# A change to a kernel

A Trainium2 kernel in Tile. Each change is traced through the code before it is run; then its result is given, and at the end why.

## The inputs

From the reference program:

~~~python
D_MODEL = 1024
BATCH = 1
SEQ = 512
DEPTH = 2
HEAD_DIM = 64
GRID_W = 64
RMS_EPS = 1e-6
NEG = -1e30
A_PATTERNS = ((128, 1), (512, 4), (2048, 16))
A_GROUPS = 3
A_HEADS = 4
A_W = A_GROUPS * A_HEADS * HEAD_DIM
A_OUT = A_HEADS * HEAD_DIM
B_HEADS = 8
B_W = B_HEADS * HEAD_DIM
B_WIN_ROWS = 8
B_WIN_COLS = 16
B_QCOLS = 16
B_KCOLS = 32
C_Q_HEADS = 8
C_KV_HEADS = 2
C_QW = C_Q_HEADS * HEAD_DIM
C_KVW = C_KV_HEADS * HEAD_DIM
C_QBLOCK = 128
ROPE_THETA = 10000.0
ROPE_AXIS_DIM = HEAD_DIM // 2
T5_BUCKETS = 32
T5_MAX_DIST = 1024
N_BRANCH = 3
GATE_W = N_BRANCH * D_MODEL
IN_SIZES = (A_W, A_W, A_W, B_W, B_W, B_W, C_QW, C_KVW, C_KVW, GATE_W)
IN_W = sum(IN_SIZES)
D_FF = math.ceil(8 * D_MODEL / 3 / 256) * 256
kernel_name = "hybrid_dilated_natten_gqa_gated_encoder"
_drawn_inputs = setup_inputs
def setup_inputs(seed: int = 0) -> dict:
    key = jax.random.key(seed)
    ks = jax.random.split(key, 14)
    f32 = jnp.float32
    nrm = lambda k, shape, s: jax.random.normal(k, shape, f32) * s
    return {
        "x": nrm(ks[0], (BATCH, SEQ, D_MODEL), 1.0),
        "rel_bias_table": nrm(ks[1], (T5_BUCKETS, A_GROUPS * A_HEADS), 0.3),
        "norm1": 1.0 + nrm(ks[2], (DEPTH, D_MODEL), 0.05),
        "w_in": nrm(ks[3], (DEPTH, D_MODEL, IN_W), D_MODEL ** -0.5),
        "qk_gain": 1.0 + nrm(ks[4], (DEPTH, 6, HEAD_DIM), 0.05),
        "nat_rpb": nrm(ks[5], (DEPTH, B_HEADS, 2 * B_WIN_ROWS - 1, 2 * B_WIN_COLS - 1), 0.3),
        "w_br_a": nrm(ks[6], (DEPTH, A_OUT, D_MODEL), A_OUT ** -0.5),
        "w_br_b": nrm(ks[7], (DEPTH, B_W, D_MODEL), B_W ** -0.5),
        "w_br_c": nrm(ks[8], (DEPTH, C_QW, D_MODEL), C_QW ** -0.5),
        "w_o": nrm(ks[9], (DEPTH, D_MODEL, D_MODEL), D_MODEL ** -0.5),
        "norm2": 1.0 + nrm(ks[10], (DEPTH, D_MODEL), 0.05),
        "w_up": nrm(ks[11], (DEPTH, D_MODEL, 2 * D_FF), D_MODEL ** -0.5),
        "w_down": nrm(ks[12], (DEPTH, D_FF, D_MODEL), D_FF ** -0.5),
    }
def setup_inputs(seed=0):
    import zlib
    import numpy as np
    out = dict(_drawn_inputs(seed))
    spreads = {}
    factors = {'norm1': 3.735, 'qk_gain': 4.637}
    for name, (base, spread) in spreads.items():
        noise = np.random.default_rng([zlib.crc32(name.encode()), seed]).standard_normal(out[name].shape)
        drawn = base * np.exp(spread * noise) if base else spread * noise
        out[name] = __import__('jax').numpy.asarray(drawn.astype(out[name].dtype))
    for name, factor in factors.items():
        out[name] = (out[name] * factor).astype(out[name].dtype)
    return out
~~~

## The kernel

This version passes the check below. Parts that the changes do not touch are left out, as marked.

~~~python
import math
from contextlib import ExitStack
import numpy as np
import concourse.bass as bass
import concourse.tile as tile
from concourse import mybir
from concourse._compat import with_exitstack
from concourse.masks import make_identity
FT = mybir.dt.float32
FR = mybir.dt.float32r
AF = mybir.ActivationFunctionType
OP = mybir.AluOpType
AX = mybir.AxisListType
S, D, HD = 512, 1024, 64
IN_W, D_FF = 7680, 2816
KT = D // 128
NEG = -1.0e30
EPS = 1e-6
EXT = (384, 256, 256)
EXT_OFF = (0, 384, 640)
EXT_W = 896
RPB = 15 * 31
PAD = 16
RPB_L = PAD + 8 * RPB + PAD
SLOTS = (12, 14, 9, 6, 3, 5)
ORDER = """
q0 kv Kd0 q1 c0 c1 Qd0 c2 Qd1 t5 c3 Qb0 c4 Vd0 Vd1 c5 Vn t5o d0 d1 c6 c7 Kd1 rpb Qb1 d2 d3 Kn Qn Kb0 n0 n1 Vb0 n2 n3
b0 b1 mrg b2 . Kb1 Vb1 b3 b4 gc3 gc1 ga3 b5 ga0 gc0 ga2 b6 b7 gc2 gb3 gb2 gb0 ga1 gb1
"""
def t5_bucket(rel):
    half, max_exact, max_dist = 16, 8, 1024
    n = np.abs(rel)
    nf = np.maximum(n, 1).astype(np.float32)
    large = max_exact + (np.log(nf / np.float32(max_exact)) / np.float32(math.log(max_dist / max_exact))
                         * np.float32(half - max_exact)).astype(np.int32)
    large = np.minimum(large, half - 1)
    return np.where(rel > 0, half, 0) + np.where(n < max_exact, n, large)
def constants():
    onehot = np.zeros((33, EXT_W), np.float32)
    for g, (rate, centre, reach, step) in enumerate(((1, 191, 64, 1), (4, 127, 64, 1), (4, 127, 124, 4))):
        for i in range(EXT[g]):
            d = i - centre
            if abs(d) <= reach and d % step == 0:
                onehot[int(t5_bucket(np.array(d * rate))), EXT_OFF[g] + i] = 1.0
            else:
                onehot[32, EXT_OFF[g] + i] = NEG
    pos = np.arange(S)
# ... lines 48 to 50 left out
    ac = (t % 64).astype(np.float32)[:, None] * inv[None, :]
    cr, sr, cc, sc = np.cos(ar), np.sin(ar), np.cos(ac), np.sin(ac)
    rope = np.stack([np.concatenate([cr, cr, cc, cc], 1), np.concatenate([-sr, sr, -sc, sc], 1)], 0)
    rope = np.ascontiguousarray(rope.reshape(2, 4, 128, 64).transpose(2, 0, 1, 3)).astype(np.float32)
    cbi, ii, cq, ck = np.meshgrid(np.arange(2), np.arange(4), np.arange(8), np.arange(8), indexing="ij")
# ... lines 56 to 67 left out
def trunk_kernel(ctx: ExitStack, tc: tile.TileContext, x_in, rel_bias_table, norm1, w_in, qk_gain, nat_rpb,
# ... lines 69 to 71 left out
    const = ctx.enter_context(tc.tile_pool(name="const", bufs=1))
    hpool = ctx.enter_context(tc.tile_pool(name="hpool", bufs=1))
    rows = ctx.enter_context(tc.tile_pool(name="rows", bufs=1))
    wts = ctx.enter_context(tc.tile_pool(name="wts", bufs=1))
    work = ctx.enter_context(tc.tile_pool(name="work", bufs=1))
    psum = ctx.enter_context(tc.tile_pool(name="psum", bufs=2, space=bass.MemoryType.PSUM))
    dram = ctx.enter_context(tc.tile_pool(name="dram", bufs=1, space=bass.MemoryType.DRAM))
    BANKS = {'mm': 3, 'S': 2, 'T': 2, 'O': 1}
    N_H, N_L, N_O, N_W, N_P, N_Z = SLOTS
    def hi_tile(name):
        return rows.tile([128, 512], FR, name=name, tag="ah", bufs=N_H)
    def lo_tile(name):
        return rows.tile([128, 512], FR, name=name, tag="al", bufs=N_L)
    def f_tile(name):
        return rows.tile([128, 512], FT, name=name, tag="o32", bufs=N_O)
    def bank(tag, name):
        return psum.tile([128, 512], FT, name=name, tag=tag, bufs=BANKS[tag])
    def f(ap):
        return ap.bitcast(FT)
    def act(out, in_, func=AF.Copy, **kw):
        return nc.scalar.activation(out, in_, func, **kw)
    def tt(out, a, b, op, eng=None):
        return (eng or nc.vector).tensor_tensor(out, a, b, op=op)
    def stt(out, a, s, b, op0, op1):
        return nc.vector.scalar_tensor_tensor(out, a, s, b, op0=op0, op1=op1)
    def mm(o, l, r, start, stop, **kw):
        return nc.tensor.matmul(o, l, r, start=start, stop=stop, **kw)
    def pos_rows(a, i, c, n):
        return bass.AP(tensor=a.tensor, offset=a.offset + 8 * i * D + c, ap=[[64 * D, 8], [D, 8], [1, n]])
    ident = const.tile([128, 128], FT, name="ident")
    make_identity(nc, ident)
    turn = const.tile([128, 128], FT, name="turn")
    act(turn[:, 0:64], ident[:, 64:128])
    act(turn[:, 64:128], ident[:, 0:64])
    ones = const.tile([128, 2], FT, name="ones")
    nc.vector.memset(ones, 1.0)
    ones_r = const.tile([128, 128], FR, name="ones_r")
    act(ones_r, ones[:, :1].to_broadcast([128, 128]))
    zeros = const.tile([40, 1], FT, name="zeros")
    nc.vector.memset(zeros, 0.0)
    mhalf = const.tile([128, 8], FT, name="mhalf")
    nc.vector.memset(mhalf, -0.5)
    xs = dram.tile([128, KT, 512], FT, name="xs")
    ext_s = dram.tile([12, EXT_W], FT, name="ext_s")
    ext_d = dram.tile([128, 4 * EXT_W], FT, name="ext_d")
    rpb_d = dram.tile([128, RPB_L], FT, name="rpb_d", bufs=2)
    gains = const.tile([128, 2, 2, KT], FT, name="gains")
    qkg = const.tile([128, 2, 6], FT, name="qkg")
    grow = const.tile([16, 2, 128], FT, name="grow")
    qrow = const.tile([12, 2, 64], FT, name="qrow")
    xr = [work.tile([128, D], FT, name="xr", tag="p", bufs=N_P) for _ in range(4)]
    def load_rows(t):
        for i in range(2):
            nc.sync.dma_start(xr[t][64 * i:64 * i + 64], pos_rows(x_in, 2 * t + i, 0, D))
# ... lines 126 to 128 left out
    natc = const.tile([128, 2, 256], FT, name="natc")
    sel = const.tile([40, 2, 2, 128], FR, name="sel")
    W2 = 4 * EXT_W
    def skew(off, steps, n):
        return bass.AP(tensor=ext_d.tensor, offset=ext_d.offset + off, ap=[list(s) for s in steps] + [[1, n]])
    bias_d = dram.tile([128, 4, 2, 128], FT, name="bias_d")
    def split(x, hi, lo, scale=None):
        if scale is None:
            act(hi, x)
            tt(lo, x, f(hi), OP.subtract)
        else:
            act(hi, x, scale=scale)
            stt(lo, x, scale, f(hi), OP.mult, OP.subtract)
    eng = {"lo": (nc.vector,), "n": 0}
    def convert(raw, nk):
        res = []
        for k in range(0, nk, 2):
            n = min(2, nk - k)
            hi = wts.tile([128, 2, 256], FR, name="whi", tag="whi", bufs=N_W)
            lo = wts.tile([128, 2, 256], FR, name="wlo", tag="wlo", bufs=N_W)
            act(hi[:, :n], raw[:, k:k + n])
            eng["n"] += 1
            tt(lo[:, :n], raw[:, k:k + n], f(hi[:, :n]), OP.subtract, eng["lo"][eng["n"] % len(eng["lo"])])
            for i in range(n):
                res.append((hi[:, i], lo[:, i]))
        return res
    def chunk(nk, fill):
        raw = wts.tile([128, 4, 256], FT, name="raw", tag="raw", bufs=2)
        fill(raw)
        return convert(raw, nk)
    def wblock(src, c0, nrow=D, r0=0):
        res = []
        for k in range(0, nrow // 128, 4):
            n = min(4, nrow // 128 - k)
            def fill(raw):
                r = r0 + k * 128
                nc.sync.dma_start(raw[:, :n], src[r:r + n * 128, c0:c0 + 256].rearrange("(k p) c -> p k c", p=128))
            res += chunk(n, fill)
        return res
    def feature_major(banks, blk, his, los):
        last = len(blk) - 1
        for m, ps in enumerate(banks):
            cs = slice(128 * m, 128 * m + 128)
            for i, (wh, wl) in enumerate(blk):
                mm(ps, wh[:, cs], his[i], i == 0, False)
                mm(ps, wh[:, cs], los[i], False, False)
                mm(ps, wl[:, cs], his[i], False, i == last)
    def token_major(banks, blk, his, los, groups=((0, 1), (2, 3))):
        last = len(blk) - 1
        for ts in groups:
            for i, (wh, wl) in enumerate(blk):
                for t in ts:
                    ps, lh, ll = banks[t // 2][:, t % 2], his(t, i), los(t, i)
                    mm(ps, lh, wh, i == 0 and t % 2 == 0, False, skip_group_check=True)
                    mm(ps, lh, wl, False, False, skip_group_check=True)
                    mm(ps, ll, wh, False, i == last, skip_group_check=True)
    def norm(xt, l, which, first=None):
        hh = hpool.tile([128, KT, 512], FR, name="hh", tag="hh")
        hl = hpool.tile([128, KT, 512], FR, name="hl", tag="hl")
        if first:
            sums = first(hh, hl)
        else:
            for k in range(KT):
                split(xt[k], hh[:, k], hl[:, k], gains[:, which, l, k:k + 1])
# ... lines 193 to 195 left out
        ms = work.tile([128, 8], FT, name="ms", tag="ms", bufs=2)
        rs = work.tile([128, 8], FT, name="rs", tag="rsx", bufs=2)
        rb = work.tile([128, 512], FT, name="rb", tag="rb", bufs=1)
        def by_position():
            dg, dh, dl = [work.tile([128, 4, 128], dt, name=n, tag="w2", bufs=3)
                          for n, dt in (("dg", FT), ("dh", FR), ("dl", FR))]
            tt(dg, ident.unsqueeze(1).to_broadcast([128, 4, 128]), rs[:, :4].unsqueeze(2).to_broadcast([128, 4, 128]),
               OP.mult)
            split(dg, dh, dl)
            ps = bank("T", "rb")
            mm(ps, ones_r, dh.rearrange("p t c -> p (t c)"), True, False)
            mm(ps, ones_r, dl.rearrange("p t c -> p (t c)"), False, True)
            act(rb, ps)
        if first:
# ... lines 210 to 214 left out
            for t in range(4):
                mm(pc[:, t:t + 1], rb[:1, t:512:4], ones[:1, :1], True, True)
            nc.vector.tensor_copy(rs[:, 4:], pc[:, :4])
            tt(ms[:, 4:], rs[:, 4:], rs[:, 4:], OP.mult)
# ... lines 219 to 221 left out
        acc = work.tile([128, 512], FT, name="acc", tag="w2", bufs=3)
        for k in range(KT):
            if k == 0:
                act(acc, xt[0], AF.Square)
            else:
                s = work.tile([128, 512], FT, name="s", tag="w2", bufs=3)
# ... lines 228 to 230 left out
        for t in range(4):
            mm(pc[:, t:t + 1], acc[:, t * 128:t * 128 + 128], ones[:, :1], True, True)
            if which == 0:
                mm(pc[:, 4 + t:5 + t], acc[:, t:512:4], ones[:, :1], True, True)
        n = 8 if which == 0 else 4
        nc.vector.tensor_scalar(ms[:, :n], pc[:, :n], 1.0 / D, EPS, op0=OP.mult, op1=OP.add)
        tt(rs[:, :n], ms[:, :n], mhalf[:, :n], OP.pow, nc.gpsimd)
# ... lines 238 to 241 left out
    def o_pos(t):
        return lambda h, k: h[:, k, 128 * t:128 * t + 128]
    def o_dil(t):
        return lambda h, k: h[:, k, t:512:4]
    def rows_first(a):
        return a.rearrange("p (i r c) -> p r i c", i=8, r=8)
    def cols_last(a):
        return a.rearrange("p (r i c) -> p r i c", r=8, i=8)
    def whole(a):
        return a
    def t5_bias():
        tbl = const.tile([33, 12], FT, name="tbl")
        nc.gpsimd.memset(tbl, 1.0)
        nc.sync.dma_start(tbl[:32], rel_bias_table)
        oneh = work.tile([33, EXT_W], FT, name="oneh", tag="p", bufs=N_P)
        nc.sync.dma_start(oneh, c_onehot)
        self32 = work.tile([40, 2, 2, 128], FT, name="self32", tag="sq", bufs=1)
        nc.sync.dma_start(self32, c_sel)
        act(sel, self32)
        ev = work.tile([12, EXT_W], FT, name="ev", tag="p", bufs=N_P)
        for c in range(0, EXT_W, 448):
            ps = bank("T", "evp")
            mm(ps[:12, :448], tbl, oneh[:, c:c + 448], True, True)
            act(ev[:, c:c + 448], ps[:12, :448])
        nc.sync.dma_start(ext_s, ev)
        dst = ext_d.rearrange("p (h w) -> p h w", h=4)
        for g in range(3):
            src = bass.AP(tensor=ext_s.tensor, offset=ext_s.offset + 4 * g * EXT_W + EXT_OFF[g],
                          ap=[[0, 128], [EXT_W, 4], [1, EXT[g]]])
            nc.sync.dma_start(dst[:, :, EXT_OFF[g]:EXT_OFF[g] + EXT[g]], src)
        nc.sync.dma_start(natc, c_nat)
        brs = []
# ... lines 274 to 283 left out
    def t5_order(brs):
        for hp, br in enumerate(brs):
            bd = f_tile("bd").rearrange("p (h g m) -> p h g m", h=2, g=2)
            for hh in range(2):
                for g in range(2):
                    act(bd[:, hh, g].rearrange("p (i r e) -> p i r e", i=8, r=8),
                        br[:, hh, g].rearrange("p (r i e) -> p i r e", r=8, i=8))
            nc.sync.dma_start(bias_d[:, 2 * hp:2 * hp + 2], bd)
    def layer(l, xt, last, first):
        W = w_in[l]
        def columns(segs):
            res = []
            for k in range(0, KT, 4):
                def fill(raw, k=k):
                    o = 0
                    for c0, n in segs:
                        nc.sync.dma_start(raw[:, :, o:o + n],
                                          W[128 * k:128 * k + 512, c0:c0 + n].rearrange("(k p) c -> p k c", p=128))
                        o += n
                res += chunk(4, fill)
            return res
        def q_cols(i):
            return [(3840 + 256 * e + 128 * i, 128) for e in range(2)]
# ... lines 307 to 310 left out
        def heads(a):
            return a.rearrange("p (t h d) -> p t h d", t=2, d=64)
        def headnorm(src, nh, eps, rp=None, regroup=False):
            n = 2 * nh * 64
            z = work.tile([128, 512], FT, name="z", tag="z", bufs=N_Z)[:, :n]
            act(z.rearrange("p (t c) -> p t c", t=2), src)
            sq = work.tile([128, 512], FT, name="sq", tag="sq", bufs=1)[:, :n]
            act(sq, z, AF.Square)
            ss = work.tile([128, 8], FT, name="ss", tag="st", bufs=16)[:, :2 * nh]
# ... lines 320 to 322 left out
            rs = work.tile([128, 8], FT, name="rs", tag="st", bufs=16)[:, :2 * nh]
# ... lines 324 to 326 left out
            if rp is not None:
                gc, gs = rp
                zc = work.tile([128, 512], FT, name="zc", tag="sq", bufs=1)[:, :n]
                tt(heads(zc), heads(z), gc.unsqueeze(2).to_broadcast([128, 2, nh, 64]), OP.mult, nc.gpsimd)
                z2 = work.tile([128, 512], FT, name="z2", tag="z", bufs=N_Z)[:, :n]
                for t in range(2):
                    c = slice(t * n // 2, (t + 1) * n // 2)
                    zv = z[:, c].rearrange("p (h x f d) -> p h x f d", h=nh, x=2, f=2)
                    z2v = z2[:, c].rearrange("p (h x f d) -> p h x f d", h=nh, x=2, f=2)
# ... lines 336 to 339 left out
                if regroup:
                    for t in range(2):
                        c = slice(t * n // 2, (t + 1) * n // 2)
                        tt(z[:, c].rearrange("p (j e d) -> p e j d", j=2, e=2),
                           z2[:, c].rearrange("p (e j d) -> p e j d", j=2, e=2),
                           zc[:, c].rearrange("p (e j d) -> p e j d", j=2, e=2), OP.add)
                else:
                    tt(z, z2, zc, OP.add)
            return z.rearrange("p (t c) -> p t c", t=2)
        def pair_T(zs, p, order):
            ps = bank("mm", "qkT")
            for t in range(4):
                z = zs[t // 2][:, t % 2, 128 * p:128 * p + 128]
                if order == "turned" and t == 3:
                    nc.tensor.transpose(ps.rearrange("p (a b) -> p a b", b=64)[:, 0:8:7], z, turn)
                else:
                    o = 128 * t + (64 if order == "turned" else 0)
                    nc.tensor.transpose(ps[:, o:o + 128], z, ident)
            return ps
        def stage(ps, g, order):
            t = work.tile([128, 512], FT, name="t", tag="w2", bufs=3)
            sc = g if g is not None else 1.0
            if order == "rows_turned":
                act(cols_last(t)[:, 1:8], rows_first(ps)[:, 0:7], scale=sc)
                act(cols_last(t)[:, 0], rows_first(ps)[:, 7], scale=sc)
            elif order == "rows":
                act(cols_last(t), rows_first(ps), scale=sc)
            else:
                act(t, ps, scale=sc)
            return t
        def finish_q(ps, g, order):
            t = stage(ps, g, order)
            res = []
            for e in range(2):
                q = hi_tile("q")
                a, b = slice(64 * e, 64 * e + 64), slice(64 - 64 * e, 128 - 64 * e)
                nc.vector.tensor_copy(q[a], t[a])
                tt(q[b], t[a], f(q[a]), OP.subtract)
                res.append(q)
            return res
        def finish_k(ps, g, order):
            t = stage(ps, g, order)
            kl = hi_tile("kl")
            res = []
            for e in range(2):
                k = lo_tile("k")
                a, b = slice(64 * e, 64 * e + 64), slice(64 - 64 * e, 128 - 64 * e)
                nc.vector.tensor_copy(k[a], t[a])
                act(k[b], t[a])
                tt(kl[a], t[a], f(k[a]), OP.subtract)
                res.append((k, kl))
            return res
        def finish_v(src, nh, r, v=None, p0=0):
            if v is None:
                v = lo_tile("v")
            n = nh // 2
            vv = v.rearrange("p (r q d) -> p r q d", q=4, d=64)[:, p0:p0 + n]
            s4 = src.rearrange("p (r e d) -> p r e d", e=2, d=64)
            if r is None:
                act(vv[:, :, 0:4:3], s4)
                tt(vv[:, :, 1:3], s4, f(vv[:, :, 0:4:3]), OP.subtract)
            else:
                act(vv[:, :, 0:4:3], s4, scale=r)
                for j in range(n):
                    stt(vv[:, j, 1:3], s4[:, j], r, f(vv[:, j, 0:4:3]), OP.mult, OP.subtract)
            return v
        def project(blk, order, post):
            banks = [bank("mm", "z").rearrange("p (t c) -> p t c", t=2) for _ in range(2)]
            token_major(banks, blk, lambda t, i: order(t)(hh, i), lambda t, i: order(t)(hl, i))
            return [post(2 * tp, banks[tp]) for tp in range(2)]
        late = []
        def settle():
            while late:
                late.pop(0)()
        def keys(segs, order, o0, gain, mode, out):
            zs = project(columns(segs), order, lambda t, ps: headnorm(ps, 4, ms[:, o0 + t:o0 + t + 2]))
            settle()
            def finish():
                for p in range(2):
                    out["k"] += finish_k(pair_T(zs, p, None), gain, mode)
            late.append(finish)
        def queries(segs, order, o0, gain, turned, mode, out):
            zs = project(columns(segs), order, lambda t, ps: headnorm(ps, 4, ms[:, o0 + t:o0 + t + 2]))
            settle()
            def finish():
                for p in range(2):
                    out["q"] += finish_q(pair_T(zs, p, turned), gain, mode)
            late.append(finish)
        def by_head(v):
            return [a.rearrange("p (h e) -> p h e", e=128) for a in v]
        def values(segs, order, o0, out):
            out["v"] = by_head(sum(project(columns(segs), order, lambda t, ps: [
                finish_v(ps[:, j], 4, rs[:, o0 + t + j:o0 + t + j + 1]) for j in range(2)]), []))
            settle()
        def values_natural(segs, out):
            v = [lo_tile("v") for _ in range(4)]
            vps = [bank("mm", "vT") for _ in range(2)]
            feature_major(vps, columns(segs), hhs, hls)
            settle()
            vts = []
            for p, ps in enumerate(vps):
                vt = work.tile([128, 512], FT, name="vt", tag="z", bufs=N_Z)
                tt(cols_last(vt), rows_first(ps), rows_first(rb), OP.mult)
                vts.append(vt)
            def finish():
                for p, vt in enumerate(vts):
                    pt = bank("mm", "vtp")
                    for t in range(4):
                        nc.tensor.transpose(pt[:, 128 * t:128 * t + 128], vt[:, 128 * t:128 * t + 128], ident)
                    for t in range(4):
                        finish_v(pt[:, 128 * t:128 * t + 128], 2, None, v[t], p)
            late.append(finish)
            out["v"] = by_head(v)
        def new_unit():
            return {"q": [], "k": []}
        def score(o, q, k, e, qs, ksl):
            kd, kl = k
            a = slice(64 * e, 64 * e + 64)
            mm(o, q[:, qs], ksl(kd), True, False)
            mm(o, q[a, qs], ksl(kl[a]), False, True)
        def merge_o(ps, e, dst, view_in, view_out):
            a, b = slice(64 * e, 64 * e + 64), slice(64 - 64 * e, 128 - 64 * e)
            sh = work.tile([128, 512], FT, name="sh", tag="sh", bufs=2)
            act(sh[a], ps[b])
            nc.vector.tensor_copy(view_out(dst[a]), view_in(ps[a]))
            tt(view_out(dst[a]), view_out(dst[a]), view_in(sh[a]), OP.add, nc.gpsimd)
        def soft_tile(sc, sp, bias, nm, den, t):
            nc.vector.tensor_tensor_reduce(sc, sp, bias, -1.0, 3.0e38, OP.add, OP.min, nm[:, t:t + 1])
            act(sc, sc, AF.Exp, bias=nm[:, t:t + 1], scale=-1.0, accum_out=den[:, t:t + 1])
        def new_stats():
            return [work.tile([128, 4], FT, name=n, tag="st", bufs=16) for n in ("nm", "den")]
        def scale_p(p, r):
            tt(p, p, r.to_broadcast([128, p.shape[1]]), OP.mult, nc.gpsimd)
        def evac_p(tp, n):
            ph = work.tile([128, 512], FR, name="ph", tag="ph", bufs=3)
            pl = work.tile([128, 512], FR, name="pl", tag="pl", bufs=2)
            split(tp[:, :n], ph[:, :n], pl[:, :n])
            return ph, pl
        def head_w(q, k, v, hv, e, bias, dst, view_in, view_out, stats=None):
            sc = work.tile([128, 4, 256], FT, name="sc", tag="p", bufs=N_P)
            nm, den = stats or new_stats()
            for half in range(2):
                sp = bank("S", "sp")
                for j in range(2):
                    t = 2 * half + j
                    if t:
                        ksl = lambda kt: kt[:, 128 * t - 128:128 * t + 128]
                    else:
                        ksl = lambda kt: kt.rearrange("p (a b) -> p a b", b=128)[:, 0:4:3]
                    score(sp[:, 256 * j:256 * j + 256], q, k, e, slice(128 * t, 128 * t + 128), ksl)
                for j in range(2):
                    t = 2 * half + j
                    soft_tile(sc[:, t], sp[:, 256 * j:256 * j + 256], bias[:, 0 if t else 1], nm, den, t)
            if stats is None:
                r = work.tile([128, 4], FT, name="r", tag="st", bufs=16)
                nc.vector.reciprocal(r, den)
                for t in range(4):
                    scale_p(sc[:, t], r[:, t:t + 1])
            ops = bank("O", "ops")
            spans = ((0, 192), (64, 320), (192, 448), (320, 512))
            for half in range(2):
                tp = bank("T", "tp")
                if half == 0:
                    parts = ((0, sc[64:128, 0, 0:128]), (64, sc[:, 1, 0:128]), (192, sc[:, 1, 128:]), (320, sc[:, 2, 0:128]))
                else:
                    parts = ((0, sc[:, 2, 128:]), (128, sc[:, 3, 0:128]), (256, sc[:, 3, 128:]), (384, sc[0:64, 0, 128:]))
                for o, src in parts:
                    n = src.shape[0]
                    idt = ident if n == 128 else (ident[64:128, 64:128] if half == 0 else ident[0:64, 0:64])
                    nc.tensor.transpose(tp[:, o:o + n], src, idt)
                ph, pl = evac_p(tp, 448)
                at = 0
                for j in range(2):
                    kb = 2 * half + j
                    a, b = spans[kb]
                    n = b - a
                    mm(ops[:, a:b], v[kb][:, hv], ph[:, at:at + n], kb == 0, False, skip_group_check=True)
                    mm(ops[:, a:b], v[kb][:, hv], pl[:, at:at + n], False, kb == 3, skip_group_check=True)
                    at += n
            merge_o(ops, e, dst, view_in, view_out)
        def head_d(u, e, bias, dst, stats):
            sc = work.tile([128, 4, 256], FT, name="sc", tag="p", bufs=N_P)
            nm, den = stats
            for half in range(2):
                sp = bank("S", "sp")
                for j in range(2):
                    cs = slice(128 * (2 * half + j), 128 * (2 * half + j) + 128)
                    for g in range(2):
                        o = 256 * j + 128 * g
                        score(sp[:, o:o + 128], u["q"][2 * g + e], u["k"][2 * g + e], e, cs, lambda kt: kt[:, cs])
                for j in range(2):
                    t = 2 * half + j
                    soft_tile(sc[:, t], sp[:, 256 * j:256 * j + 256], bias, nm, den, t)
            ops = bank("O", "ops")
            for g in range(2):
                tp = bank("T", "tp")
                for t in range(4):
                    nc.tensor.transpose(tp[:, 128 * t:128 * t + 128], sc[:, t, 128 * g:128 * g + 128], ident)
                ph, pl = evac_p(tp, 512)
                for t in range(4):
                    cs = slice(128 * t, 128 * t + 128)
                    mm(ops[:, cs], u["v"][t][:, 2 * g + e], ph[:, cs], g == 0 and t == 0, False, skip_group_check=True)
                    mm(ops[:, cs], u["v"][t][:, 2 * g + e], pl[:, cs], False, g == 1 and t == 3, skip_group_check=True)
            merge_o(ops, e, dst, lambda a: a.rearrange("p (r s) -> p r s", r=4),
                    lambda a: a.rearrange("p (s r) -> p r s", r=4))
        def head_c(q, k, v, e, dst):
            ops = bank("O", "ops")
            for half in range(2):
                sc = work.tile([128, 2, 512], FT, name="sc", tag="p", bufs=N_P)
                nm, den, r = [work.tile([128, 2], FT, name=n, tag="st", bufs=16) for n in ("nm", "den", "r")]
                for j in range(2):
                    t = 2 * half + j
                    sp = bank("S", "sp")
                    score(sp, q, k, e, slice(128 * t, 128 * t + 128), whole)
                    nc.vector.tensor_reduce(nm[:, j:j + 1], sp, axis=AX.X, op=OP.max, negate=True)
                    act(sc[:, j], sp, AF.Exp, bias=nm[:, j:j + 1], accum_out=den[:, j:j + 1])
                    nc.vector.reciprocal(r[:, j:j + 1], den[:, j:j + 1])
                    scale_p(sc[:, j], r[:, j:j + 1])
                qs = slice(256 * half, 256 * half + 256)
                for kp in range(2):
                    tp = bank("T", "tp")
                    for i in range(2):
                        for j in range(2):
                            o = 256 * i + 128 * j
                            kb = 2 * kp + i
                            nc.tensor.transpose(tp[:, o:o + 128], sc[:, j, 128 * kb:128 * kb + 128], ident)
                    ph, pl = evac_p(tp, 512)
                    for i in range(2):
                        kb = 2 * kp + i
                        cs = slice(256 * i, 256 * i + 256)
                        mm(ops[:, qs], v[kb][:, e], ph[:, cs], kb == 0 and half == 0, False, skip_group_check=True)
                        mm(ops[:, qs], v[kb][:, e], pl[:, cs], False, kb == 3 and half == 1, skip_group_check=True)
            merge_o(ops, e, dst, whole, whole)
        def part_stats(name):
            return work.tile([128, 4, 2, 4], FT, name=name, tag=name, bufs=1)
        def attend_dilated(u, h):
            if h % 2 == 0:
                u["bias"] = work.tile([128, 2, 256], FT, name="bd", tag="bias", bufs=2)
                nc.sync.dma_start(u["bias"], bias_d[:, h:h + 2].rearrange("p h g k -> p h (g k)"))
                u["o"] = f_tile("og")
                od.append(u["o"])
            head_d(u, h % 2, u["bias"][:, h % 2], u["o"], (sd[:, :, 0, h], sd[:, :, 1, h]))
        def attend_near(u, h):
            if h % 2 == 0:
                on.append(f_tile("og"))
            b0 = work.tile([128, 2, 256], FT, name="b0", tag="bias", bufs=2)
            nc.sync.dma_start(b0[:, 0], skew(h * EXT_W + 127, [[W2 - 1, 128]], 256))
            nc.gpsimd.memset(b0[:, 1], NEG)
            nc.sync.dma_start(b0[0:64, 1, 128:256], skew(h * EXT_W + 127, [[W2 - 1, 64]], 128))
            nc.sync.dma_start(b0[64:128, 1, 0:128], skew(h * EXT_W + 255 + 64 * (W2 - 1), [[W2 - 1, 64]], 128))
            head_w(u["q"][h], u["k"][h], u["v"], h, h % 2, b0, on[h // 2], cols_last, rows_first,
                   (sn[:, :, 0, h], sn[:, :, 1, h]))
        def merge_groups(parts):
            (sd, od), (sn, on) = parts
            sn_d = dram.tile([512, 8], FT, name="sn_d", bufs=2)
            flat = sn.rearrange("p t k h -> p t (k h)")
            by_tile = bass.AP(tensor=sn_d.tensor, offset=sn_d.offset + 64 * 8, ap=[[8, 128], [128 * 8, 3], [1, 8]])
            nc.sync.dma_start(by_tile, flat[:, 1:4])
            nc.sync.dma_start(sn_d[448:512], flat[0:64, 0])
            nc.sync.dma_start(sn_d[0:64], flat[64:128, 0])
            sa = work.tile([128, 4, 2, 4], FT, name="sa", tag="sa", bufs=1)
            for e in range(2):
                src = bass.AP(tensor=sn_d.tensor, offset=sn_d.offset + 32 * e, ap=[[64, 8], [512, 8], [1, 32]])
                nc.sync.dma_start(sa[e:128:2].rearrange("p t k h -> p (t k h)"), src)
            w = work.tile([128, 4, 2, 4], FT, name="w", tag="wm", bufs=1)
            mn = work.tile([128, 4, 4], FT, name="mn", tag="mn", bufs=1)
            tt(mn, sd[:, :, 0], sa[:, :, 0], OP.min)
            for i, st in enumerate((sd, sa)):
                tt(w[:, :, i], st[:, :, 0], mn, OP.subtract)
            act(w, w, AF.Exp, scale=-1.0)
            for i, st in enumerate((sd, sa)):
                tt(st[:, :, 1], st[:, :, 1], w[:, :, i], OP.mult)
            tt(mn, sd[:, :, 1], sa[:, :, 1], OP.add)
# ... lines 613 to 616 left out
            for t in range(4):
                nc.tensor.transpose(ps[:8, 128 * t:128 * t + 128], w[:, t].rearrange("p k h -> p (k h)"), ident)
            src, view = ps[:8].rearrange("p (r s) -> p r s", r=4), lambda a: a.rearrange("p (s r) -> p r s", r=4)
            sc = rows.tile([40, 512], FR, name="sc", tag="al", bufs=N_L)
            act(sc, zeros.to_broadcast([40, 512]))
            act(view(sc[:8]), src)
            tt(view(sc[32:]), src, f(view(sc[:8])), OP.subtract)
            oa = [f_tile("oa") for _ in range(2)]
            for i, o in enumerate((od, on)):
                for p in range(2):
                    ps = bank("T", "scb")
                    mm(ps, sel[:, i, p], sc, True, True)
                    if i == 0:
                        tt(oa[p], o[p], ps, OP.mult)
                    else:
                        tt(o[p], o[p], ps, OP.mult)
                        tt(oa[p], oa[p], o[p], OP.add, nc.gpsimd)
            return oa
        def rope_tables(i):
            gcs = work.tile([128, 2, 4, 64], FT, name="gcs", tag="gcs", bufs=2)
            rope = work.tile([128, 2, 4, 64], FT, name="rope", tag="bias", bufs=2)
            nc.sync.dma_start(rope, c_rope)
            g = work.tile([128, 64], FT, name="g", tag="g", bufs=1)
            nc.sync.dma_start(g, bass.AP(tensor=qk_gain.tensor, offset=qk_gain.offset + (6 * l + 4 + i) * 64,
                                           ap=[[0, 128], [1, 64]]))
            if i == 0:
# ... lines 643 to 652 left out
        def kv_c(out):
            gk = rope_tables(1)
            v2 = [lo_tile("v2") for _ in range(2)]
            def post(t, ps):
                for j in range(2):
                    finish_v(ps[:, j, 128:256], 2, rs[:, t + j:t + j + 1], v2[t // 2], j)
                return headnorm(ps[:, :, 0:128], 2, ms[:, t:t + 2], (gk[:, 0, t:t + 2], gk[:, 1, t:t + 2]))
            zs = project(columns([(4352, 256)]), o_pos, post)
            settle()
            late.append(lambda: out["k"].extend(finish_k(pair_T(zs, 0, None), None, None)))
            out["v"] = [v2[t // 2][:, 256 * (t % 2):256 * (t % 2) + 256].rearrange("p (h e) -> p h e", e=128)
                        for t in range(4)]
        def queries_c(i, gq, out):
            zs = project(columns(q_cols(i)) if i else first_block, o_pos,
                         lambda t, ps: headnorm(ps, 4, ms[:, t:t + 2], (gq[:, 0, t:t + 2], gq[:, 1, t:t + 2]), True))
            settle()
            def finish():
                for j in range(2):
                    out["q"].append(finish_q(pair_T(zs, j, None), None, None))
            late.append(finish)
        def replicate_rpb():
            pads = work.tile([128, PAD], FT, name="pads", tag="pads", bufs=1)
            nc.vector.memset(pads, 0.0)
            nc.sync.dma_start(rpb_d[:, 0:PAD], pads)
            nc.sync.dma_start(rpb_d[:, RPB_L - PAD:], pads)
            nc.sync.dma_start(rpb_d[:, PAD:RPB_L - PAD], bass.AP(
                tensor=nat_rpb.tensor, offset=nat_rpb.offset + l * 8 * RPB, ap=[[0, 128], [1, 8 * RPB]]))
        def nat_bias(h):
            run = work.tile([128, 2, 249], FT, name="run", tag="run", bufs=1)
            for kind, n in ((0, 249), (1, 233)):
                for cbi in range(2):
                    shift = 7 - 8 * cbi if kind == 0 else 7 + 8 * cbi
                    base = PAD + h * RPB + 31 * 7 + shift + 64 * cbi * RPB_L
                    nc.sync.dma_start(run[64 * cbi:64 * cbi + 64, kind, :n],
                                      bass.AP(tensor=rpb_d.tensor, offset=rpb_d.offset + base,
                                              ap=[[8 * RPB_L - 31, 8], [RPB_L - 1, 8], [1, n]]))
            b = work.tile([128, 2, 256], FT, name="bb", tag="bias", bufs=2)
            for kind in range(2):
                r2 = run[:, kind]
                o = b[:, kind].rearrange("p (i r c) -> p i r c", i=4, r=8)
                for kk in range(2):
                    src = bass.AP(tensor=r2.tensor, offset=r2.offset + (16 * kk if kind == 0 else 0),
                                  ap=[list(r2.ap[0]), [8, 2], [31, 8], [1, 8]])
                    tt(o[:, 2 * kk:2 * kk + 2], src,
                       natc[:, kind, 128 * kk:128 * kk + 128].rearrange("p (i r c) -> p i r c", i=2, r=8),
                       OP.add, nc.gpsimd)
            return b
        def attend_c(h):
            p, e = divmod(h, 2)
            if e == 0:
                oc.append(f_tile("oc"))
            head_c(uc["q"][p][e], uc["k"][e], uc["v"], e, oc[p])
        def attend_b(h):
            if h % 2 == 0:
                ob.append(f_tile("ob"))
            u = ub[h // 4]
            head_w(u["q"][h % 4], u["k"][h % 4], u["v"], h % 4, h % 2, nat_bias(h), ob[h // 2], whole, whole)
        def dil_cols(base, hp):
            return [(base + 256 * g + 128 * hp, 128) for g in (1, 2)]
# ... lines 712 to 714 left out
        def gate(b, mp):
            o, wb = ((oa, w_br_a[l]), (ob, w_br_b[l]), (oc, w_br_c[l]))[b]
            eng["lo"] = (nc.vector,)
            if b not in halves:
                halves[b] = [], []
                for p in o:
                    h_, l_ = hi_tile("oh"), lo_tile("ol")
                    split(p, h_, l_)
                    halves[b][0].append(h_)
                    halves[b][1].append(l_)
            gb = wblock(W, 4608 + b * 1024 + mp * 256)
            if b == 2:
                def fill(raw):
                    for e in range(2):
                        nc.sync.dma_start(
                            raw[64 * e:64 * e + 64],
                            wb[256 * e:256 * e + 256, mp * 256:mp * 256 + 256].rearrange("(j d) c -> d j c", d=64))
                bb = chunk(4, fill)
            else:
                bb = wblock(wb, mp * 256, nrow=len(o) * 128)
            pgs = [bank("mm", "pg") for _ in range(2)]
            feature_major(pgs, gb, hhs, hls)
            tgs = []
            for pg in pgs:
                tg = work.tile([128, 512], FT, name="tg", tag="z", bufs=N_Z)
# ... lines 740 to 744 left out
            for j in range(2):
# ... lines 746 to 748 left out
                if done[m] == 1:
                    merged[m] = f_tile("mrg")
                    stt(merged[m], tg, 1.0, pb, OP.add, OP.mult)
                else:
                    stt(tg, tg, 1.0, pb, OP.add, OP.mult)
                    tt(merged[m], merged[m], tg, OP.add, nc.gpsimd if done[m] == 2 else nc.vector)
                if done[m] == 3:
                    mh[m], ml[m] = hi_tile("mh"), lo_tile("ml")
                    split(merged[m], mh[m], ml[m], 0.5)
        gain = [qkg[:, l, i:i + 1] for i in range(6)]
        uc, ud, un, ub = new_unit(), [new_unit(), new_unit()], new_unit(), [new_unit(), new_unit()]
        sd, sn = part_stats("dil"), part_stats("near")
        oa, oc, od, on, ob = [], [], [], [], []
        gq = rope_tables(0)
        brs = []
        steps = {
            "q0": lambda: queries_c(0, gq, uc),
            "q1": lambda: queries_c(1, gq, uc),
            "kv": lambda: kv_c(uc),
            "t5": lambda: brs.extend(t5_bias() if l == 0 else []),
            "t5o": lambda: t5_order(brs),
            "Kn": lambda: keys([(768, 256)], o_pos, 0, gain[1], "rows", un),
# ... lines 771 to 808 left out
        for npair in (4, 4, 3):
            yh, yl = [], []
            for mp in range(p0, p0 + npair):
# ... lines 812 to 816 left out
                for pa in pas:
                    ar = work.tile([128, 512], FT, name="ar", tag="w2", bufs=3)
                    tt(ar, pa, rb, OP.mult)
                    tg = work.tile([128, 512], FT, name="tg", tag="z", bufs=N_Z)
# ... lines 821 to 826 left out
                for tg, pb in zip(tgs, pbs):
                    tt(tg, tg, pb, OP.mult)
                    h_, l_ = hi_tile("yh"), lo_tile("yl")
                    split(tg, h_, l_, 0.5)
                    yh.append(h_)
# ... lines 832 to 843 left out
    def load(hh, hl):
# ... lines 845 to 849 left out
        def gain_columns(n):
            gT = bank("O", "gT")
            nc.tensor.transpose(gT[:, 0:16], grow[:, n], ident[:16, :16])
            nc.vector.tensor_copy(gains[:, n].rearrange("p l k -> p (l k)"), gT[:, 0:16])
        gain_columns(0)
        sums = work.tile([128, 4, 2], FT, name="sums", tag="st", bufs=16)
        tags = ("T", "T", "S", "S", "O", "mm", "T", "T")
        kept = []
        for t in range(4):
            cs = slice(128 * t, 128 * t + 128)
            for half in range(2):
                ps = bank(tags[2 * t + half], "xT")
                for j in range(4):
                    o = 512 * half + 128 * j
                    nc.tensor.transpose(ps[:, 128 * j:128 * j + 128], xr[t][:, o:o + 128], ident)
                ks = slice(4 * half, 4 * half + 4)
                ps4 = ps.rearrange("p (k c) -> p k c", k=4)
                kept.append((t, half, ps4))
                xg = work.tile([128, 4, 128], FT, name="xg", tag="w2", bufs=3)
                tt(xg, ps4, gains[:, 0, 0, ks].unsqueeze(2).to_broadcast([128, 4, 128]), OP.mult)
                split(xg, hh[:, ks, cs], hl[:, ks, cs])
            if t % 2:
                for u, half, ps4 in kept:
                    for j in range(4):
                        dst = xt[4 * half + j][:, 128 * u:128 * u + 128]
                        if j % 2:
                            nc.vector.tensor_copy(dst, ps4[:, j])
                        else:
                            act(dst, ps4[:, j])
                kept = []
            for half in range(2):
                s = work.tile([128, 512], FT, name="s", tag="w2", bufs=3)
                act(s, xr[t][:, 512 * half:512 * half + 512], AF.Square, accum_out=sums[:, t, half:half + 1])
        total = work.tile([128, 4], FT, name="total", tag="st", bufs=16)
        tt(total, sums[:, :, 0], sums[:, :, 1], OP.add)
        gain_columns(1)
        qT = bank("O", "qT")
        nc.tensor.transpose(qT[:, 0:12], qrow.rearrange("p j d -> p (j d)"), ident[:12, :12])
        nc.vector.tensor_copy(qkg.rearrange("p l i -> p (l i)"), qT[:, 0:12])
        for i in (0, 2, 4):
            nc.vector.tensor_scalar(qkg[:, :, i], qkg[:, :, i], 0.125, None, op0=OP.mult)
        return total
    def finish(xt, l, npair, p0, yh, yl):
        xo = [[rows.tile([128, 512], FT, name="xo", tag="al", bufs=N_L) for _ in range(2)] for _ in range(4)]
        for half in range(2):
            for t in range(4):
                ps = bank("T", "xo_ps")
                for j in range(4):
                    nc.tensor.transpose(ps[:, 128 * j:128 * j + 128], xt[4 * half + j][:, 128 * t:128 * t + 128], ident)
                act(xo[t][half], ps)
        for mp in range(4):
            blk = wblock(w_down[l], mp * 256, nrow=npair * 256, r0=p0 * 256)
            banks = [bank("mm", "pd").rearrange("p (t c) -> p t c", t=2) for _ in range(2)]
            token_major(banks, blk, lambda t, i: yh[i][:, 128 * t:128 * t + 128],
                        lambda t, i: yl[i][:, 128 * t:128 * t + 128],
                        ((0, 1), (2, 3)) if mp < 3 else ((0, 1), (2,), (3,)))
            for t in range(4):
                o = xo[t][mp // 2][:, 256 * (mp % 2):256 * (mp % 2) + 256]
# ... lines 908 to 911 left out
    for l in range(depth):
        xt = layer(l, xt, l == depth - 1, load if l == 0 else None)
_INS = ["x", "rel_bias_table", "norm1", "w_in", "qk_gain", "nat_rpb", "w_br_a", "w_br_b", "w_br_c", "w_o",
        "norm2", "w_up", "w_down"]
_CONSTS = ["onehot", "rope", "nat", "sel"]
_OUTS = [((1, 512, 1024), "float32")]
def kernel(**inputs):
# ... lines 919 to 922 left out
    from concourse.bass_utils import run_bass_kernel_spmd as _run
    nc = _bacc.Bacc("TRN2", target_bir_lowering=False, num_devices=1)
    arrays, args = {}, []
    consts = constants()
    for name in _INS + _CONSTS:
        a = _np.ascontiguousarray(consts[name] if name in consts else inputs[name])
        arrays[f"in_{name}_dram"] = a
        args.append(nc.dram_tensor(f"in_{name}_dram", a.shape, _mybir.dt.from_np(a.dtype), kind="ExternalInput").ap())
    for i, (shape, dtype) in enumerate(_OUTS):
        dt = _mybir.dt.from_np(_np.dtype(dtype))
        args.append(nc.dram_tensor(f"out_{i}_dram", shape, dt, kind="ExternalOutput").ap())
    with _tile.TileContext(nc, schedule_with_timeline_sim=True) as tc:
        trunk_kernel(tc, *args)
    r = _run(nc, [arrays], core_ids=[0])
    return r.results[0]["out_0_dram"]
~~~

## The check

Each version is built for the chip and then run in the instruction-level simulator with its race detector on. The run must end, and the outputs must be finite and agree with the reference within bounds. A version can fail by a data race, a semaphore race, a deadlock, NaN or inf, wrong values, a read of memory that it has not written, or a refusal by the build. The simulator fills memory that was never written with NaN and refuses most reads of bytes that still belong to an earlier tile. Tile gives a tile its slot at its first write; tiles of one tag take their slots in the order in which the code first writes them, while other ready work may be reordered; a deadlock over slots is found when the kernel is built.

## Change 1, to the kernel above

~~~diff
--- before.py
+++ after.py
@@ -379,14 +379,14 @@
             return res
         def finish_k(ps, g, order):
             t = stage(ps, g, order)
-            kl = hi_tile("kl")
             res = []
             for e in range(2):
-                k = lo_tile("k")
+                k, kl = lo_tile("k"), hi_tile("kl")
                 a, b = slice(64 * e, 64 * e + 64), slice(64 - 64 * e, 128 - 64 * e)
                 nc.vector.tensor_copy(k[a], t[a])
                 act(k[b], t[a])
                 tt(kl[a], t[a], f(k[a]), OP.subtract)
+                act(kl[b], f(kl[a]))
                 res.append((k, kl))
             return res
         def finish_v(src, nh, r, v=None, p0=0):
@@ -452,11 +452,10 @@
             out["v"] = by_head(v)
         def new_unit():
             return {"q": [], "k": []}
-        def score(o, q, k, e, qs, ksl):
+        def score(o, q, k, qs, ksl):
             kd, kl = k
-            a = slice(64 * e, 64 * e + 64)
             mm(o, q[:, qs], ksl(kd), True, False)
-            mm(o, q[a, qs], ksl(kl[a]), False, True)
+            mm(o, q[:, qs], ksl(kl), False, True)
         def merge_o(ps, e, dst, view_in, view_out):
             a, b = slice(64 * e, 64 * e + 64), slice(64 - 64 * e, 128 - 64 * e)
             sh = work.tile([128, 512], FT, name="sh", tag="sh", bufs=2)
@@ -486,7 +485,7 @@
                         ksl = lambda kt: kt[:, 128 * t - 128:128 * t + 128]
                     else:
                         ksl = lambda kt: kt.rearrange("p (a b) -> p a b", b=128)[:, 0:4:3]
-                    score(sp[:, 256 * j:256 * j + 256], q, k, e, slice(128 * t, 128 * t + 128), ksl)
+                    score(sp[:, 256 * j:256 * j + 256], q, k, slice(128 * t, 128 * t + 128), ksl)
                 for j in range(2):
                     t = 2 * half + j
                     soft_tile(sc[:, t], sp[:, 256 * j:256 * j + 256], bias[:, 0 if t else 1], nm, den, t)
@@ -500,14 +499,12 @@
             for half in range(2):
                 tp = bank("T", "tp")
                 if half == 0:
-                    parts = ((0, sc[64:128, 0, 0:128]), (64, sc[:, 1, 0:128]), (192, sc[:, 1, 128:]), (320, sc[:, 2, 0:128]))
+                    parts = (sc[:, 0, 0:128], sc[:, 1, 0:128], sc[:, 1, 128:], sc[:, 2, 0:128])
                 else:
-                    parts = ((0, sc[:, 2, 128:]), (128, sc[:, 3, 0:128]), (256, sc[:, 3, 128:]), (384, sc[0:64, 0, 128:]))
-                for o, src in parts:
-                    n = src.shape[0]
-                    idt = ident if n == 128 else (ident[64:128, 64:128] if half == 0 else ident[0:64, 0:64])
-                    nc.tensor.transpose(tp[:, o:o + n], src, idt)
-                ph, pl = evac_p(tp, 448)
+                    parts = (sc[:, 2, 128:], sc[:, 3, 0:128], sc[:, 3, 128:], sc[:, 0, 128:])
+                for i, src in enumerate(parts):
+                    nc.tensor.transpose(tp[:, 128 * i:128 * i + 128], src, ident)
+                ph, pl = evac_p(tp[:, 64 - 64 * half:], 448)
                 at = 0
                 for j in range(2):
                     kb = 2 * half + j
@@ -526,7 +523,7 @@
                     cs = slice(128 * (2 * half + j), 128 * (2 * half + j) + 128)
                     for g in range(2):
                         o = 256 * j + 128 * g
-                        score(sp[:, o:o + 128], u["q"][2 * g + e], u["k"][2 * g + e], e, cs, lambda kt: kt[:, cs])
+                        score(sp[:, o:o + 128], u["q"][2 * g + e], u["k"][2 * g + e], cs, lambda kt: kt[:, cs])
                 for j in range(2):
                     t = 2 * half + j
                     soft_tile(sc[:, t], sp[:, 256 * j:256 * j + 256], bias, nm, den, t)
@@ -550,7 +547,7 @@
                 for j in range(2):
                     t = 2 * half + j
                     sp = bank("S", "sp")
-                    score(sp, q, k, e, slice(128 * t, 128 * t + 128), whole)
+                    score(sp, q, k, slice(128 * t, 128 * t + 128), whole)
                     nc.vector.tensor_reduce(nm[:, j:j + 1], sp, axis=AX.X, op=OP.max, negate=True)
                     act(sc[:, j], sp, AF.Exp, bias=nm[:, j:j + 1], accum_out=den[:, j:j + 1])
                     nc.vector.reciprocal(r[:, j:j + 1], den[:, j:j + 1])
~~~

### Trace

1. The hunks, in diff order.
   - `finish_k`: one `hi_tile("kl")` per call becomes one per `e`. Tag "ah" (12 slots) now takes two tiles per call. A new `act(kl[b], f(kl[a]))` fills the other 64 partitions.
   - `score`: drops `e`; the second matmul contracts 128 partitions of `q` and `kl` instead of 64.
   - `head_w` score call: signature only.
   - `head_w` transposes: four full 128-column blocks into `tp` (bank tag "T"), identity always `ident`, `evac_p` given `tp[:, 64 - 64 * half:]`.
   - `head_d` and `head_c` calls: signature only.

2. Does the new activation read and write defined bytes? For e=0, `tt(kl[a], t[a], f(k[a]), OP.subtract)` writes partitions 0-63 and `act(kl[b], f(kl[a]))` then writes 64-127. For e=1 the halves swap. Both halves of each `kl` are written under its own name before `score` reads it. ScalarE may read and write SBUF, and Tile tracks the cross-engine read-after-write. Closed by the `act` line.

3. Do the values of the score change? `finish_q` puts the high part of head e in `q[a]` and the residual in `q[b]`. `kd` holds the rounded key in both halves, so the first matmul gives qh*kh + ql*kh. The second now gives qh*kl + ql*kl, where the old one gave qh*kl. The added term is the missing small product, so accuracy does not fall. Both matmuls write the same bank region with start then stop, as before.

4. Does the full transpose keep the columns right? At half 0, block 0 comes from `sc[:, 0, 0:128]`, whose columns 64-127 are queries 64-127 of that tile. `tp[:, 64:]` then `[:, :448]` covers columns 64-511: 64 + 128 + 128 + 128. The spans (0,192) and (64,320) consume 192 + 256 = 448. At half 1, `tp[:, 0:]` takes 384 columns plus the first 64 of `sc[:, 0, 128:]`, queries 0-63; spans 256 + 192 = 448. Each transpose output is 128 fp32 columns inside one 512-column bank. All of `sc` is written by four `soft_tile` calls. Closed.

5. The slot count of "ah" remains. `N_H` is 12. `finish_q` takes two per call, and `finish_k` now two where it took one. `keys` and `queries` defer their finish to the next projection's `settle()`, so first writes come in the order of deferred finishes. For the first steps of `ORDER`: q0 4, kv 2 (was 1), Kd0 4 (was 2), q1 4, Qd0 4, Qd1 4, Qb0 4. Running totals: 4, 6, 10, 14, 18, 22, 26. These steps' lambdas are partly left out; unit sizes come from `u["q"][2 * g + e]` in `head_d` and `ub[h // 4]`, `u["q"][h % 4]` in `attend_b`: four q per unit.

6. Does the early part jam? Total 14 needs two frees: c0 and c1 use only q0 and kv, and free two q. Total 18 needs six: c2 to c5 provide four more. That leaves c's last two q, its two kl, Kd0's 4 and Qd0's 4, which is 12. Qd1 then waits for d0. Can d0 run? It needs Vd0, whose "mm" banks follow Qd1's transposes. Those transposes are evacuated by `stage` into tag "w2" (3 slots), so Qd1's two `t` tiles hold two of them and the banks are free. Vd0's values take "al" tiles: 4 for c, 4 for Kd0, 4 for Vd0, 12 of 14. So d0 and d1 run and free 4 q and, with one `kl` per e, 4 kl. Total 26 minus 14 gives 12: it fits exactly. No jam here.

7. The middle. c6 and c7 free two q and two kl: 8 live (Qd1, Qb0). Kd1 finishes at Qb1's `settle()`: 12. d2 and d3 free Qd1 and Kd1, 8 tiles: 4 live, Qb0's. Kn's `settle()` runs Qb1's finish: 8 live.

8. Next in `ORDER`: `Kn Qn Kb0 n0 n1 Vb0 n2 n3 b0`. Kn's finish runs at Qn's `settle()`. Its printed step `keys([(768, 256)], ...)` calls `finish_k` for p=0 and p=1, so 4 `kl`: 8 + 4 = 12, full. Qn's finish runs at Kb0's `settle()` and wants a 13th slot for its first `q`.

9. Can anything free a slot first? The 12 live tiles are Qb0's q (4), Qb1's q (4) and Kn's kl (4).
   - Kn's kl are read last in `attend_near` through `u["k"][h]`, together with `u["q"][h]`, which are Qn's tiles, the blocked ones.
   - Qb0's q are read by `attend_b` for h 0-3 with `u["k"][h % 4]`, from Kb0. Kb0's finish also writes `hi_tile("kl")`, later in the same tag, so it stands behind Qn.
   - Qb1's q wait for Kb1, later still.
   
   Reordering other ready work does not help: every reader needs an "ah" tile that comes at or after the blocked write.

10. Does the same count contradict the old code? Before: Qb0 4, Qb1 4, Kn 2, making 10. Qn's p=0 call took slots 11 and 12. n0 and n1 need only `q[0]`, `q[1]` and the shared `kl` of p=0; they then free three slots, enough for the two q of p=1. After that n2 and n3 drain. So the old count of 14 demanded passes with 12 slots, by two slots of margin at the moment Qn begins. The change uses up exactly those two.

11. Could a left-out line alter this? The lambdas for Qb0, Qb1 and Qn are not printed, but `attend_b` indexes four q in each of two units and `attend_near` four q in `un`, and `ORDER` fixes their places. Only the finish functions fill those lists. `SLOTS` is not touched.

12. Weighing. The arithmetic, the transposed layout and the writes of `kl` hold up. The slot cycle at Qn is met on any schedule: Qn's q wait for a slot held by Kn's kl and the Qb q, and those wait for Qn and Kb0. Tile finds such a cycle over slots when it builds the kernel. The forecast is a deadlock over tag "ah".

Verdict before the run: it deadlocks (chance of passing: 4 in 100).

### Result

The version deadlocked.

~~~text
DeadlockException: Deadlock detected!
Tile run_4278 (needed by I-4279, InstDMACopy from kernel.py::683) is waiting for a slot of tag 'run' (without tag= or offset=, a tile's tag is its name) of pool 'work' (bufs=1); all of that tag's slots are held by run_4210.
Tile g_9710 (needed by I-9711, InstDMACopy from kernel.py::637) is waiting for a slot of tag 'g' (without tag= or offset=, a tile's tag is its name) of pool 'work' (bufs=1); all of that tag's slots are held by g_9563.
Tile b0_4099 (needed by I-4101, InstMemset from kernel.py::584) is waiting for a slot of tag 'bias' of pool 'work' (bufs=2); all of that tag's slots are held by b0_3816, b0_3871.
Tile q_3795 (needed by I-3796, InstTensorCopy from kernel.py::376) is waiting for a slot of tag 'ah' of pool 'rows' (bufs=12); all of that tag's slots are held by kl_3619, kl_3625, kl_3638, kl_3644, q_2167, q_2170, q_2180, q_2183, q_3454, q_3457, q_3467, q_3470.
Tile t_4084 (needed by I-4085, InstActivation from kernel.py::92) is waiting for a slot of tag 'w2' of pool 'work' (bufs=3); all of that tag's slots are held by t_3792, t_3806, t_4065.
Tile sq_4589 (needed by I-4590, InstActivation from kernel.py::92) is waiting for a slot of tag 'sq' (without tag= or offset=, a tile's tag is its name) of pool 'work' (bufs=1); all of that tag's slots are held by sq_4579.
Tile raw_5059 (needed by I-5060, InstDMACopy from kernel.py::726) is waiting for a slot of tag 'raw' (without tag= or offset=, a tile's tag is its name) of pool 'wts' (bufs=2); all of that tag's slots are held by raw_5039, raw_5049.
Tile whi_5041 (needed by I-5043, InstActivation from kernel.py::92) is waiting for a slot of tag 'whi' (without tag= or offset=, a tile's tag is its name) of pool 'wts' (bufs=6); all of that tag's slots are held by whi_4924, whi_4928, whi_4934, whi_4938, whi_4945, whi_4949.
If the tiles on a line above must be live at the same time, raise bufs= for their tag or give some of them another tag.
[cut]
~~~

## Trying a fix

Steps 8 and 9 found this: `q_3795` wants a 13th "ah" slot while four `kl` (Kn) and eight `q` (Qb0, Qb1) hold all 12. The per-head `kl` sets it off. A repair must let Qn precede Qb1, leaving SBUF unchanged. The message is cut.

~~~diff
--- before.py
+++ after.py
@@ -25,5 +25,5 @@
 SLOTS = (12, 14, 9, 6, 3, 5)
 ORDER = """
-q0 kv Kd0 q1 c0 c1 Qd0 c2 Qd1 t5 c3 Qb0 c4 Vd0 Vd1 c5 Vn t5o d0 d1 c6 c7 Kd1 rpb Qb1 d2 d3 Kn Qn Kb0 n0 n1 Vb0 n2 n3
+q0 kv Kd0 q1 c0 c1 Qd0 c2 Qd1 t5 c3 Qb0 c4 Vd0 Vd1 c5 Vn t5o d0 d1 c6 c7 Kd1 rpb Qn d2 d3 Kn Qb1 Kb0 n0 n1 Vb0 n2 n3
 b0 b1 mrg b2 . Kb1 Vb1 b3 b4 gc3 gc1 ga3 b5 ga0 gc0 ga2 b6 b7 gc2 gb3 gb2 gb0 ga1 gb1
 """
~~~

Qb0, Qn and Kn now fill exactly 12 "ah" slots. Qb1's `q` tiles then wait for n0 and n1, which need only finished tiles and free four. Kb0's four `kl` wait for n2 and n3, which free the other four. The same two projections trade places, so `settle()` calls and space totals stay. Later, Qb1 and Kb1 take eight slots, and b4 frees two before `ga3` needs them. The risk is zero slack and the unprinted steps. Chance of passing: 85 in 100.

The patched version passed the check.

The run confirms that the build orders every first write with 12 "ah" slots, and the outputs pass; the patched version was not run on a chip. The patch cures the slot cycle and keeps the whole change. It gives up Qb1's place before d2: its `q` now wait for n0 and n1. "A repair must let Qn precede Qb1" is too strong even with SBUF unchanged: by the same count, holding back Qb0 instead would also leave Qn its four slots, though that order was not run. What Qn and Qb1 run was inferred from left-out lambdas.

## Why change 1 failed

The deciding rule comes from the check's text: slots of one tag are given at first write, in code order. A full tag therefore moves on only if some holder can be released without a tile that the tag has yet to give. Before the change, the `kl` shared by both heads kept these lines safe, since it left Qn room for its first two `q`. The other stuck tags likely queue behind "ah".

On a chip. The build stops while the instructions are being ordered, so no program exists and nothing reaches a chip.

The trace in hindsight. The forecast was right. Step 9 decided it, on step 8's count of 12 live tiles, and step 10 holds on why the old code had two slots of margin.

Steps 5 and 7 to 9 relied on partly left-out step lambdas. Steps 5 and 11 said so, and inferred four `q` per unit from the indexing. The holder list bears that out, and it fits the finding of steps 6 and 7 that the earlier steps of `ORDER` fit in 12 slots. The patched version, with only `ORDER` altered, passed with the new activation, the extra product and the full transposes together, which supports steps 2 to 4 without testing any of them alone.

To carry over. When a change makes a helper take more tiles of a shared tag, recount that tag's live tiles along the order of first writes, deferred finishes included, and ask at each full point whether any holder can be released without a tile that the same tag has yet to give.
